# A change to a kernel

A Trainium2 kernel in raw Bass. Each change is traced through the code before it is run; then its result is given, and at the end why.

## The inputs

From the reference program:

~~~python
D_MODEL = 2048
BATCH = 1
SEQ = 512
DEPTH = 1
S5_WIDTH = D_MODEL // 4
S5_GROUP = 16
S5_GROUPS = S5_WIDTH // S5_GROUP
S5_STATE = 64
S5_DT_MIN = 1e-3
S5_DT_MAX = 1e-1
POOL_WIDTH = D_MODEL // 4
POOL_WINDOWS = (2, 4, 8, 16)
POOL_NGROUPS = len(POOL_WINDOWS)
POOL_GROUP = POOL_WIDTH // POOL_NGROUPS
GLA_HEADS = 4
GLA_V_WIDTH = D_MODEL // 2
GLA_K_WIDTH = GLA_V_WIDTH // 2
GLA_DK = GLA_K_WIDTH // GLA_HEADS
GLA_DV = GLA_V_WIDTH // GLA_HEADS
GLA_GATE_RANK = 16
GLA_TAU = 16.0
GLA_CHUNK = 64
MIX_WIDTH = S5_WIDTH + POOL_WIDTH + GLA_V_WIDTH
IN_SPLITS = (S5_WIDTH, POOL_WIDTH, GLA_K_WIDTH, GLA_K_WIDTH, GLA_V_WIDTH, GLA_GATE_RANK, GLA_V_WIDTH)
IN_WIDTH = sum(IN_SPLITS)
D_FF = 5632
CONV_WIDTH = 3
PLE_DIM = 256
EPS = 1e-6
kernel_name = "hymba_s5_pool_gla_hybrid"
~~~

The reference program's inputs, by name, type and shape:

~~~text
x: float32 [1, 512, 2048]
p: float32 [1, 1, 512, 256]
norm_mix_w: float32 [1, 2048]
w_in: float32 [1, 2048, 4112]
s5_a_re: float32 [1, 32, 64]
s5_a_im: float32 [1, 32, 64]
s5_log_dt: float32 [1, 32]
s5_b_re: float32 [1, 32, 64, 16]
s5_b_im: float32 [1, 32, 64, 16]
s5_c_re: float32 [1, 32, 16, 64]
s5_c_im: float32 [1, 32, 16, 64]
s5_d: float32 [1, 512]
s5_w_glu: float32 [1, 512, 512]
s5_b_glu: float32 [1, 512]
pool_w: float32 [1, 4, 128, 128]
pool_scale: float32 [1, 512]
gla_w_a2: float32 [1, 16, 512]
gla_b_a: float32 [1, 512]
gla_norm_w: float32 [1, 256]
w_out: float32 [1, 2048, 2048]
norm_ffn_w: float32 [1, 2048]
w_up: float32 [1, 2048, 11264]
conv_w: float32 [1, 3, 5632]
conv_b: float32 [1, 5632]
w_down: float32 [1, 5632, 2048]
norm_ple_w: float32 [1, 2048]
w_ple: float32 [1, 256, 2048]
w_pg: float32 [1, 2048, 2048]
final_norm_w: float32 [2048]
~~~

## The kernel

This version passes the check below. Parts that the changes do not touch are left out, as marked.

~~~python
from contextlib import ExitStack, contextmanager
import math
import concourse.bass as bass
from concourse import mybir
P = 128
SEQ = 512
D = 2048
KT = D // P
D_FF = 5632
FT = D_FF // P
QUARTERS = 4
QT = FT // QUARTERS
# ... lines 13 to 46 left out
FAST = FT - STD_PAIRS
PRODUCTS = 7
# ... lines 49 to 51 left out
HALF_K = KT // 2
RING = 4
BLOCK = HALF_K * P
A11, S3, S2, S1, A12, A22, S4 = range(PRODUCTS)
# ... lines 56 to 58 left out
GATES = KT // 2
# ... lines 60 to 115 left out
def build(nc, A):
    with ExitStack() as ctx:
        def sb(name, shape, dt=F32, where=ctx):
            return where.enter_context(nc.sbuf_tensor(name, shape, dt))
        def sem(name):
            return ctx.enter_context(nc.semaphore(name))
# ... lines 122 to 125 left out
        fast_x = ExitStack()
        xb = {b: sb(f"x_block{b}", [P, HALF_K, 2, HALF_T], F32R, fast_x) for b in (S1, A12, A22, S4)}
        fast_x.close()
        down_x = ExitStack()
        mid_b = [sb(f"mid_b_{h}", [P, QT, SEQ], F32R, down_x) for h in ("hi", "lo")]
        mid_raw = sb("mid_raw", [P, 2 * MID_SLOTS, SEQ], where=down_x)
        down_x.close()
        gate_x = ExitStack()
        gb = {b: sb(f"gate_block{b}", [P, HALF_K, 2, HALF_T], F32R, gate_x) for b in (A12, A22, S4, S1)}
        gate_x.close()
        ple_x = ExitStack()
        sb("ple_edge", [P, 16 * SEQ], where=ple_x)
        ple_stage = sb("ple_stage", [P, PLE_SLOTS, SEQ], where=ple_x)
        p_hi = sb("p_hi", [P, PLE_KT, SEQ], F32R, ple_x)
        sb("ple_edge_b", [P, 6 * SEQ], where=ple_x)
        p_raw = sb("p_raw", [P, PLE_KT, SEQ], where=ple_x)
        ple_x.close()
# ... lines 143 to 145 left out
        w_hi = [sb(f"w_hi{s}", [P, D], F32R) for s in range(2)]
        w_lo = [sb(f"w_lo{s}", [P, D], F32R) for s in range(2)]
        Y = sb("Y", [P, KT, SEQ])
# ... lines 149 to 155 left out
        mix = ExitStack()
        QKV = sb("QKV", [P, KT, SEQ], where=mix)
        causal = sb("causal_sb", [P, P], U32, mix)
        low_rank = sb("low_rank", [COPIES * 2 * RANK, SEQ], where=mix)
# ... lines 160 to 162 left out
        s5 = ExitStack()
        Q = [sb(f"Q{s}", [P, 2, PER_BATCH, STEPS + 1, 32], where=s5) for s in range(2)]
        intra = sb("intra", [P, PER_BATCH, P], where=s5)
        drive = [sb(f"drive{z}", [P, PER_BATCH, P], where=s5) for z in range(2)]
        y_blocks = sb("y_blocks", [P, PER_BATCH, BLOCKS], where=s5)
        s5s = sb("s5s", [P, 20, PAIRS], where=s5)
        powers = sb("powers", [P, 2, PAIRS, STEPS + 1], where=s5)
        back = sb("back", [P, 2, PAIRS, STEPS], where=s5)
        s5.close()
        gla = ExitStack()
        log_a = sb("log_a", [P, SEQ], where=gla)
        e_buf = sb("e_buf", [P, SEQ], where=gla)
        k_dec = sb("k_dec", [P, SEQ], where=gla)
        k_tok = sb("k_tok", [P, 4, P], where=gla)
        sc = sb("sc", [P, 4, P], where=gla)
        k_cross = sb("k_cross", [P, SPANS, CHUNK], where=gla)
        S = sb("S", [P, SPANS - 1, DV], where=gla)
        decay = sb("decay", [P, CHUNKS], where=gla)
        corr = sb("corr_sb", [P, POOL_TILES, 16], where=gla)
        span_decay = sb("span_decay", [P, SPANS], where=gla)
        gla.close()
        mix.close()
        outp = ExitStack()
        x_res = sb("x_res", [P, KT, SEQ], where=outp)
        outp.close()
        gate_s = ExitStack()
        for b in (A11, S3, S2):
            gb[b] = sb(f"gate_block{b}", [P, HALF_K, 2, HALF_T], F32R, gate_s)
        gate_s.close()
        fast_s = ExitStack()
        sb("edge_s", [P, 72], where=fast_s)
        for b in (S3, S2, A11):
            xb[b] = sb(f"x_block{b}", [P, HALF_K, 2, HALF_T], F32R, fast_s)
        fast_s.close()
        fast_t = ExitStack()
        sb("edge_t", [P, 72], where=fast_t)
        sb("x_block_S3_place", [P, 2 * HALF_K, HALF_T], where=fast_t)
# ... lines 200 to 205 stand in the diff
        parts_p = ExitStack()
        sb("p_edge", [P, 2 * SEQ], where=parts_p)
        p_lo = sb("p_lo", [P, PLE_KT, SEQ], F32R, parts_p)
        parts_p.close()
        conv_acc = sb("conv_acc", [P, SEQ])
        silu_g = sb("silu_g", [P, SEQ])
        val = sb("val", [P, SEQ])
# ... lines 213 to 228 left out
        first_k, second_k = slice(0, HALF_K), slice(HALF_K, KT)
# ... lines 230 to 232 left out
        x_of = {S3: T3, S2: T2, A11: B11, S1: T1, A12: B21, A22: T4, S4: B22}
# ... lines 234 to 276 left out
        lo_made = sem("lo_made")
# ... lines 278 to 362 left out
        s3_made = sem("s3_made")
        s1_in, S1_FROM = y_in[2:4], 16 * PER_BATCH
        s1_made = sem("s1_made")
        s_made = sem("s_made")
        blk_hi = sem("blk_hi")
        blk_lo = sem("blk_lo")
# ... lines 369 to 399 left out
        gb_hi, GB_HI = xb_hi_made, PRODUCTS
        gb_lo, GB_LO = xb_lo_made, PRODUCTS
        h_back, H_BACK = s5_in, 80
        raw_in, RAW_IN = {A11: x_in[0], S3: x_in[1], A12: x_in[2], A22: x_in[3]}, 16
        g_sums, G_SUMS = s_made, 2 * FAST + 1
# ... lines 405 to 424 left out
        def num(i, each, at):
            return at if i is None else each * i + at
        def ring(tensors, c, b, rows=False):
            slot = (PRODUCTS * c + b) % RING
            block = tensors[(1, 0)[slot // 2]][:, slot % 2 * BLOCK:(slot % 2 + 1) * BLOCK]
            return block.rearrange("p (k t) -> p k t", t=HALF_T) if rows and b == S1 and c else block
        def raw_block(c, b):
            gate, value = up_raw[c % 2]
            return {S3: value[:, 0:BLOCK], S2: value[:, 0:BLOCK], A11: gate[:, 0:BLOCK], S1: gate[:, 0:BLOCK] if c == 0 else s1_raw[c % 2],
# ... lines 434 to 440 stand in the diff
        def sums_made(c, b):
            return {S2: 2 * c + min(c, 1) + 1, S1: 2, S4: 2 * c + 3}[b]
        def place(c, b, part=0, width=1):
            at = {A11: 0, A12: 0, S2: 1, S1: 2, S4: 2, S3: 3, A22: 3}[b]
            return bank[(4, 0)[c % 2] + at][:, part * HALF_T:(part + width) * HALF_T]
        def mid_chunk(m):
# ... lines 447 to 449 left out
        def mid_from(q, t):
            if q == 0:
                return Y[:, HALF_K + t if t < HALF_K else t - 3, :]
# ... lines 453 to 469 left out
        def _(sp):
# ... lines 471 to 492 left out
            for n in range(IN_TILES):
# ... lines 494 to 506 left out
                src = A["w_in_g"] if n == N_G else A["w_in"][n - (n > N_G)]
                if n == 0:
                    sp.dma_start(params[:], A["params"]).then_inc(params_in, 16)
                    for g in range(len(X_GROUPS) - 1):
                        gs = slice(X_GROUPS[g], X_GROUPS[g + 1])
                        sp.dma_start(Y[:, gs, :], A["x"][:, gs, :]).then_inc(x_in[g], 16)
# ... lines 513 to 518 left out
                if n == 1:
                    sp.dma_start(ident[:], A["ident"]).then_inc(s5_in, 16)
                    sp.dma_start(iota_t, A["iota"][:, 0:BLOCKS]).then_inc(s5_in, 16)
                    for c in range(2):
                        sp.dma_start(B_in[c], A["s5_b"][:, c, :]).then_inc(s5_in, 16)
                    sp.dma_start(CM.rearrange("p z (i r) -> p z i r", r=32), A["s5_c"]).then_inc(s5_in, 16)
                    sp.dma_start(causal[:], A["causal"]).then_inc(a2_in, 16)
                    sp.dma_start(w_a2[:], A["w_a2"]).then_inc(a2_in, 16)
                if n == HEAD_SLOT + 2:
                    sp.wait_ge(y_added, S5_TILES)
                    sp.dma_start(Y[:, 12:16, :], A["w_glu"]).then_inc(glu_in, 16)
                    sp.dma_start(corr[:], A["corr"]).then_inc(a2_in, 16)
                if n == HEAD_SLOT + 5:
                    sp.wait_ge(glu_done, 4)
                    sp.dma_start(w_pool, A["w_pool"]).then_inc(wpool_in, 16)
# ... lines 534 to 536 left out
            sp.dma_start(x_res[:, 0:2, :], A["x"][:, 0:2, :]).then_inc(xres_in[0], 16)
# ... lines 538 to 541 left out
            for i in range(1, KT // 2):
# ... lines 543 to 545 left out
                sp.dma_start(x_res[:, two, :], A["x"][:, two, :]).then_inc(xres_in[i % 2], 16)
                keep_h(i - 1)
            for s in range(2):
                weights(STD0 + s, 0, A["w_up"][s], W_FULL)
            keep_h(KT // 2 - 1)
            for n in range(2, 2 * STD_PAIRS):
                weights(STD0 + n, 0, A["w_up"][n], W_FULL)
            def up_in_raw(i, c):
                src = [A["w_up"][num(i, 2 * FAST_UNROLL, 2 * (c + STD_PAIRS) + z)] for z in range(2)]
                if i is not None or c >= 2:
                    sp.wait_ge(blk_lo, num(i, FAST_UNROLL * PRODUCTS, PRODUCTS * (c - 1)))
                for z in range(2):
                    sp.dma_start(up_raw[c % 2][z], src[z]).then_inc(up_in[c % 2], 16)
                if i is not None or c:
                    if i is None and c == 1:
                        sp.wait_ge(xb_lo_made, A12 + 2)
                    sp.dma_start(s1_raw[c % 2], src[1][:, 0:BLOCK].rearrange("p (k t) -> p k t", t=HALF_T)).then_inc(s1_in[c % 2], 16)
# ... lines 563 to 572 left out
            sp.wait_ge(xb_lo_made, PRODUCTS)
            sp.wait_ge(mid_out, 16 * QT)
            sp.wait_ge(blk_lo, PRODUCTS * (FAST - 1))
            sp.dma_start(Y[:, 8:12, :], mid_dram[0:4].rearrange("t p n -> p t n")).then_inc(first_mid_in[0], 16)
            for s in range(2):
                weights(DOWN0 + s, 0, A["w_down"][s], W_DOWN, free=False)
            sp.wait_ge(blk_lo, PRODUCTS * (FAST - 1) + S1 + 1)
            sp.dma_start(Y[:, 12:16, :], mid_dram[4:8].rearrange("t p n -> p t n")).then_inc(first_mid_in[1], 16)
            sp.wait_ge(blk_lo, PRODUCTS * FAST)
            sp.dma_start(Y[:, 5:HALF_K, :], mid_dram[HALF_K:QT].rearrange("t p n -> p t n")).then_inc(first_mid_in[2], 16)
            sp.dma_start(Y[:, 0:5, :], h_dram[:, 0:5, :]).then_inc(h_in[0], 16)
            def rest_of_h():
                sp.wait_ge(mid_lo_made, QT)
                sp.dma_start(Y[:, 5:HALF_K, :], h_dram[:, 5:HALF_K, :]).then_inc(h_in[1], 16)
                sp.dma_start(Y[:, HALF_K:KT, :], h_dram[:, HALF_K:KT, :]).then_inc(h_in[2], 16)
            def mid_in_raw(m):
                first, n, at = mid_chunk(m)
                if m < MID_SLOTS:
                    sp.wait_ge(product_done, PRODUCTS * FAST)
# ... lines 592 to 603 left out
            for q in range(QUARTERS):
                for i in range(KT // 2):
                    if q < QUARTERS - 1 and i < MID_CHUNKS:
                        mid_in_raw(MID_CHUNKS * q + i)
                    for s in range(2):
                        j = KT * q + 2 * i + s
                        if j >= 2:
                            weights(DOWN0 + j, 0, A["w_down"][j], W_DOWN)
                    if q == 0 and i == 1:
                        rest_of_h()
                    if q == QUARTERS - 1 and i == 0:
                        sp.wait_ge(mid_out, 16 * FT)
                        sp.wait_ge(mid_lo_made, FT)
                        sp.dma_start(p_raw[:], A["p"]).then_inc(p_landed, 16)
                    if q == QUARTERS - 1 and i >= 2:
                        park_h(i - 2)
            for s in range(2):
                weights(PLE0 + s, 0, A["w_ple"][s], W_FULL)
            park_h(KT // 2 - 2)
            park_h(KT // 2 - 1)
            def gate_raw_in(c, b):
                if c == 0:
                    sp.wait_ge(lo_made, PLE0 + (1 if b in (S3, A22) else 2))
# ... lines 627 to 635 stand in the diff
                if n:
                    sp.wait_ge(ple_used, n)
                c = n // 2
                sp.dma_start(ple_in_use[:], ple_dram[:, 2 * c + 1 - n % 2, :]).then_inc(ple_landed, 16)
            for b in (S3, A22, A11, A12):
                gate_raw_in(0, b)
            for j in range(KT):
                sp.wait_ge(ple_out, j + 1)
                sp.dma_start(ple_dram[:, j, :], ple_stage[:, j % PLE_SLOTS, :]).then_inc(ple_sent[j % PLE_SLOTS][0], 16)
            ple_all_sent(sp)
# ... lines 646 to 664 stand in the diff
                sp.wait_ge(out_made, e + 1)
                sp.dma_start(A["out"][:, POOL_OUT, in_half(e)], Y[:, POOL_OUT, in_half(e)]).then_inc(written, 16)
            for j in OUT_ORDER:
                sp.wait_ge(*((out_pool_made, j + 1) if j < POOL_OUT else (out_made, (j + 2 if j < KT - 2 else 2 * KT - 1 - j) - POOL_OUT)))
                sp.dma_start(A["out"][:, j, :], Y[:, j, :]).then_inc(written, 16)
            sp.wait_ge(written, 16 * (KT + 1))
        @block.tensor
        def _(pe):
# ... lines 673 to 676 left out
            def rank_tile(slot, out):
                for k in range(KT):
                    w = w_hi[slot][:, COPIES * 2 * k * RANK:COPIES * 2 * (k + 1) * RANK]
# ... lines 680 to 682 left out
            def tile(slot, out, x_h, x_l, kts, before=None, front=False):
                for k in range(kts):
# ... lines 685 to 687 left out
                    last = product(out, w_hi[slot][:, ks], w_lo[slot][:, ks], x_h[:, k, :], x_l[:, k, :],
# ... lines 689 to 692 left out
            def value_tile(half, s, slot):
                for j in range(SPANS):
# ... lines 695 to 697 left out
                    for kk in range(KT // V_SLOTS):
                        k, ws = V_SLOTS * s + kk, slice(kk * SEQ, (kk + 1) * SEQ)
                        last = product(bank[V_BANKS[half][j]][:], xs_hi[:, k, js], xs_lo[:, k, js], w_hi[slot][:, ws],
                                       w_lo[slot][:, ws], k == 0, k == KT - 1, onto=True)
# ... lines 702 to 939 left out
            def fast_pair(i, c, first=False):
                for b in range(PRODUCTS):
                    pe.wait_ge(blk_lo, num(i, FAST_UNROLL * PRODUCTS, PRODUCTS * c + b + 1))
# ... lines 943 to 998 left out
            def gate_pair(c):
                for b in range(PRODUCTS):
                    pe.wait_ge(blk_lo, gate_index(c, b) + 1)
                    if c == 0:
                        pe.wait_ge(gb_lo, GB_LO + 4 * HALF_K + (LATE.index(b) + 1 if b in LATE else 0))
# ... lines 1004 to 1029 left out
            pe.wait_ge(value_sq, VALUE_SQ + GATES)
# ... lines 1031 to 1036 left out
            for j in range(4):
                if j % 2 == 0:
                    pe.wait_ge(gate_sq, GATE_SQ + GATES + j // 2)
# ... lines 1040 to 1051 left out
        def _(act):
# ... lines 1053 to 1055 left out
            def w_half(c, e=0, width=W_FULL, used=0):
                landed(act, c, e)
                act.wait_ge(tile_done, 2 * e + (c - 1 - used))
                nc.scalar.activation(w_hi[c % 2][:, 0:width], w_raw[c % 2][:, 0:width], ACT.Copy).then_inc(hi_made, 1)
            def w_half_halves(n):
                landed(act, n)
                for half in range(2):
                    hs = slice(half * D // 2, (half + 1) * D // 2)
                    nc.scalar.activation(w_hi[n][:, hs], w_raw[n][:, hs],
                                         ACT.Copy).then_inc((hi_begun, hi_made)[half], 1)
            def w_half_rank():
# ... lines 1067 to 1071 left out
                nc.scalar.activation(w[:, :, :, 0, :], raw, ACT.Copy).then_inc(hi_made, 1)
            def w_first(c):
                landed(act, c)
                nc.scalar.activation(w_hi[c % 2][:], w_raw[c % 2][:], ACT.Copy).then_inc(hi_made, 1)
# ... lines 1076 to 1112 left out
            def keep_y(c):
# ... lines 1114 to 1116 left out
                nc.scalar.activation(y_blocks[:], bank[7][:].rearrange("p (i n) -> p i n", i=PER_BATCH),
                                     ACT.Copy).then_inc(y_blocks_made, 1)
# ... lines 1119 to 1145 left out
            def head_tokens(h):
                act.wait_ge(k_turned, h + 1)
                nc.scalar.activation(k_tok[:], bank[2][:].rearrange("p (j d) -> p j d", j=4),
                                     ACT.Copy).then_inc(k_tok_made, 1)
# ... lines 1150 to 1169 left out
            def split_a2():
                act.wait_ge(a2_in, 32)
                nc.scalar.activation(w_a2_parts[:], w_a2[:], ACT.Copy).then_inc(rank_hi, 1)
            def split_g():
                act.wait_ge(evacuated, N_G + 1)
                nc.scalar.activation(g_parts[:], g_lr[:], ACT.Copy).then_inc(rank_hi, 1)
# ... lines 1176 to 1203 left out
            nc.scalar.activation(rstd[:], bank[7][:], ACT.Copy).then_inc(rstd_made, 1)
# ... lines 1205 to 1280 left out
            nc.scalar.activation(rstd[:], bank[2][:], ACT.Copy).then_inc(rstd_made, 1)
            def mid_half(q, t):
                if q == 0:
                    act.wait_ge(first_mid_in[t // 4], FIRST_MID[t // 4])
                    act.wait_ge(product_done, PRODUCTS * (FAST - 1) + S2 + 1)
                else:
                    m = MID_CHUNKS * (q - 1) + t // 2
                    act.wait_ge(mid_in[m % MID_SLOTS], 16 * (m // MID_SLOTS + 1))
                    if q == 1:
                        act.wait_ge(product_done, PRODUCTS * FAST)
                    else:
                        act.wait_ge(tile_done, DOWN0 + KT * (q - 1))
                nc.scalar.activation(mids[q % 2][0][:, t, :], mid_from(q, t), ACT.Copy).then_inc(mid_hi_made, 1)
# ... lines 1294 to 1303 left out
            def x_block_half(b, made, n):
                act.wait_ge(made, n)
                nc.scalar.activation(xb[b][:, :, 0, :], x_of[b], ACT.Copy).then_inc(xb_hi_made, 1)
            def block_half(i, c, b):
# ... lines 1308 to 1310 left out
                if b == S3:
                    act.wait_ge(*((s3_made, num(i, 16 * FAST_UNROLL, 16 * c)) if c else (first_s3_made, 1)))
# ... lines 1313 to 1318 left out
                nc.scalar.activation(ring(w_hi, c, b, True), raw_block(c, b), ACT.Copy).then_inc(blk_hi, 1)
            def keep_m1(i, c):
                act.wait_ge(product_done, num(i, FAST_UNROLL * PRODUCTS, PRODUCTS * c + A11 + 1))
                if i is not None or c:
                    act.wait_ge(u2_made, num(i, FAST_UNROLL, c))
                nc.scalar.activation(m_one, place(c, A11, 0, 2), ACT.Copy).then_inc(m1_kept, 1)
            def take_c11(i, c):
                act.wait_ge(product_done, num(i, FAST_UNROLL * PRODUCTS, PRODUCTS * c + A12 + 1))
                act.wait_ge(conv_made, num(i, FAST_UNROLL, c + STD_PAIRS))
                nc.scalar.activation(c11, place(c, A12), ACT.Copy).then_inc(m1_kept, 1)
            def fast_pair(i, c, first=False, last=False):
                block_half(i, c, S1)
                if first:
                    x_block_half(A12, x_normed, KT)
                else:
                    first_tap(i, c - 1)
                block_half(i, c, A12)
                if not first:
                    silu(i, c + STD_PAIRS - 1)
                if first:
                    x_block_half(S4, x_normed, KT)
                block_half(i, c, A22)
                keep_m1(i, c)
                block_half(i, c, S4)
# ... lines 1343 to 1345 left out
                else:
                    block_half(i, c + 1, A11)
                    block_half(i, c + 1, S3)
                take_c11(i, c)
                if not last:
                    block_half(i, c + 1, S2)
            for f in range(STD_PAIRS):
                if f < STD_PAIRS - 1:
                    w_half(STD0 + 2 * f + 2)
                if f == 1:
                    x_block_half(S3, x_summed, 1)
                    x_block_half(A11, x_normed, KT)
                if f == 2:
                    x_block_half(S2, x_summed, 3)
# ... lines 1360 to 1363 left out
            block_half(None, 0, A11)
            block_half(None, 0, S3)
            act.wait_ge(front_read, KT // 2 + 1)
            x_block_half(S1, x_summed, 2)
            x_block_half(A22, x_summed, 4)
            act.wait_ge(tile_done, DOWN0)
            block_half(None, 0, S2)
# ... lines 1371 to 1377 left out
            act.wait_ge(product_done, PRODUCTS * FAST - 2)
# ... lines 1379 to 1381 left out
            act.wait_ge(product_done, PRODUCTS * FAST)
# ... lines 1383 to 1387 left out
            def scale_h(i):
                act.wait_ge(h_kept, 16 * (KT + 2 * i + 2))
                for k in (i, i + HALF_K):
                    nc.scalar.activation(Y[:, k, :], Y[:, k, :], ACT.Identity, scale=par("ple", k)).then_inc(h_scaled, 1)
                act.wait_ge(h_scaled, H_SCALED + 2 * i + 2)
                nc.scalar.activation(gb[A11][:, i, 0, :], Y[:, i, first_t], ACT.Copy).then_inc(gb_hi, 1)
            def first_sums_half(i):
                act.wait_ge(t_made, T_MADE + 4 * i + 2)
                nc.scalar.activation(gb[S1][:, i, 0, :], sum_a, ACT.Copy).then_inc(gb_hi, 1)
                nc.scalar.activation(gb[S3][:, i, 0, :], sum_b, ACT.Copy).then_inc(gb_hi, 1)
            def second_sum_half(i):
                act.wait_ge(t_made, T_MADE + 4 * i + 3)
                nc.scalar.activation(gb[S2][:, i, 0, :], sum_a, ACT.Copy).then_inc(gb_hi, 1)
            def ple_copy(j):
                if j >= PLE_SLOTS:
                    ple_row_sent(act, j - PLE_SLOTS)
                act.wait_ge(ple_done, j + 1)
                nc.scalar.activation(ple_stage[:, j % PLE_SLOTS, :], bank[3 + j % 4][:], ACT.Copy).then_inc(ple_out, 1)
            def late_half(b, src):
                act.wait_ge(t_made, T_MADE + 4 * HALF_K)
                act.wait_ge(h_scaled, H_SCALED + KT)
                if b == S4:
# ... lines 1410 to 1421 stand in the diff
                    act.wait_ge(product_done, gate_index(c, b) - (RING - 1))
                nc.scalar.activation(ring(w_hi, FAST + c, b), gate_raw(b), ACT.Copy).then_inc(blk_hi, 1)
            for q in range(QUARTERS):
                for j in range(KT):
                    last_q = q == QUARTERS - 1
                    if last_q and j == 2:
                        act.wait_ge(p_landed, P_LANDED + 16)
                        act.wait_ge(mid_lo_made, FT)
                        for k in range(PLE_KT):
                            nc.scalar.activation(p_hi[:, k, :], p_raw[:, k, :], ACT.Copy).then_inc(p_hi_made, 1)
                    c = KT * q + j + DOWN0 + 2
                    w_half(c, width=W_DOWN if c < DOWN_END else W_FULL)
# ... lines 1434 to 1456 left out
            late_half(A12, B21)
            ple_copy(6)
            ple_copy(7)
            gate_half(0, A11)
# ... lines 1461 to 1464 left out
            late_half(A22, T4)
            for j in range(11, KT):
                ple_copy(j)
            gate_half(0, S2)
            gate_half(0, S1)
            root(2, norm4[:, 1, :], norm4[:, 0, :])
            late_half(S4, B22)
# ... lines 1472 to 1484 left out
            for c in range(GATES):
                if c:
                    gate_half(c, S1)
                gate_half(c, A12)
# ... lines 1489 to 1491 left out
                gate_half(c, A22)
                if c:
                    gate_square(c, c_gate, 2 * c - 2, h_made, gate_sq)
                if c == 0:
                    act.wait_ge(rstd_spread, 3)
                    nc.scalar.activation(rstd[:], bank[2][:], ACT.Copy).then_inc(rstd_made, 1)
                gate_half(c, S4)
                if c >= 2:
                    scale_pair(c - 2)
                if c < GATES - 1:
                    gate_half(c + 1, A11)
                    gate_half(c + 1, S3)
                    gate_half(c + 1, S2)
                else:
                    scale_pair(c - 1)
                    gate_sigmoid(GATES, c_gate, gate_ready, gate_made, in_half(0))
# ... lines 1508 to 1511 left out
            act.wait_ge(value_sq, VALUE_SQ + GATES)
# ... lines 1513 to 1515 left out
            act.wait_ge(gate_sq, GATE_SQ + GATES + 1)
            scale_out(KT - 2)
            act.wait_ge(rstd_spread, 5)
            nc.scalar.activation(rstd[:], bank[7][:], ACT.Copy).then_inc(rstd_made, 1)
        @block.vector
        def _(dve):
# ... lines 1522 to 1875 left out
            def block_rest(i, c, b):
                g = num(i, FAST_UNROLL * PRODUCTS, PRODUCTS * c + b)
                dve.wait_ge(blk_hi, g + 1)
                tt(ring(w_lo, c, b, True), raw_block(c, b), ring(w_hi, c, b, True).bitcast(F32), ALU.subtract).then_inc(blk_lo, 1)
            def first_s3():
                dve.wait_ge(up_in[0], 32)
                tt(raw_block(0, S3), raw_block(0, S3), raw_block(0, A11), ALU.add).then_inc(first_s3_made, 1)
            def sum_s2(i, c):
                dve.wait_ge(blk_lo, num(i, FAST_UNROLL * PRODUCTS, PRODUCTS * c + S3 + 1))
                tt(raw_block(c, S2), raw_block(c, A22), raw_block(c, S2), ALU.add).then_inc(s_made, 1)
            def first_s1():
                dve.wait_ge(s_made, 1)
                dve.wait_ge(blk_lo, A11 + 1)
                tt(raw_block(0, S1), raw_block(0, S2), raw_block(0, S1), ALU.subtract).then_inc(s_made, 1)
            def sum_s4(i, c):
                dve.wait_ge(s_made, num(i, 2 * FAST_UNROLL, sums_made(c, S2)))
                dve.wait_ge(blk_lo, num(i, FAST_UNROLL * PRODUCTS, PRODUCTS * c + A12 + 1))
                tt(raw_block(c, S4), raw_block(c, S4), raw_block(c, S2), ALU.add).then_inc(s_made, 1)
            def join_m(i, c):
                dve.wait_ge(m1_kept, num(i, 2 * FAST_UNROLL, 2 * c + 1))
                dve.wait_ge(product_done, num(i, FAST_UNROLL * PRODUCTS, PRODUCTS * c + S2 + 1))
# ... lines 1897 to 1903 left out
            def take_c22(i, c):
                dve.wait_ge(product_done, num(i, FAST_UNROLL * PRODUCTS, PRODUCTS * c + S1 + 1))
# ... lines 1906 to 1908 left out
                tt(c22, c22, place(c, S1, 1), ALU.subtract).then_inc(c22_made, 1)
            def begin_c21(i, c):
                dve.wait_ge(product_done, num(i, FAST_UNROLL * PRODUCTS, PRODUCTS * c + A22 + 1))
                return links.inc(tt(c21, u2, place(c, A22), ALU.subtract))
            def end_c21(i, c, begun):
                dve.wait_ge(v_link, begun)
                tt(c21, c21, place(c, A22, 1), ALU.subtract).then_inc(c21_made, 1)
            def take_c11(i, c):
                dve.wait_ge(m1_kept, num(i, 2 * FAST_UNROLL, 2 * c + 2))
                tt(c11, c11, place(c, A12, 1), ALU.add).then_inc(c11_made, 1)
            def take_c12(i, c):
                dve.wait_ge(product_done, num(i, FAST_UNROLL * PRODUCTS, PRODUCTS * c + S4 + 1))
                link(tt(c12, place(c, S4), u2, ALU.subtract))
                tt(c12, c12, place(c, S4, 1), ALU.add).then_inc(c12_made, 1)
# ... lines 1923 to 2012 left out
            def add_down(q, j):
# ... lines 2014 to 2019 left out
                if q == 0 and j == HALF_K:
# ... lines 2021 to 2030 left out
            def gate_block_rest(b, i, src, n):
                dve.wait_ge(gb_hi, GB_HI + n)
                tt(gb[b][:, i, 1, :], src, gb[b][:, i, 0, :].bitcast(F32), ALU.subtract).then_inc(gb_lo, 1)
            def first_sums(i):
                dve.wait_ge(h_scaled, H_SCALED + 2 * i + 2)
                t_sum(sum_a, Y[:, i, first_t], Y[:, i, second_t])
                t_sum(sum_b, Y[:, i + HALF_K, second_t], Y[:, i, second_t])
            def first_rests(i):
                gate_block_rest(A11, i, Y[:, i, first_t], 4 * i + 1)
                dve.wait_ge(t_made, T_MADE + 4 * i + 2)
                gate_block_rest(S1, i, sum_a, 4 * i + 2)
                gate_block_rest(S3, i, sum_b, 4 * i + 3)
                dve.wait_ge(gb_lo, GB_LO + 4 * i + 2)
                t_sum(sum_a, Y[:, i + HALF_K, second_t], sum_a, ALU.add)
            def second_rest(i):
                dve.wait_ge(t_made, T_MADE + 4 * i + 3)
                gate_block_rest(S2, i, sum_a, 4 * i + 4)
                t_sum(Y[:, i, first_t], sum_a, Y[:, i + HALF_K, first_t])
                dve.wait_ge(gb_lo, GB_LO + 4 * i + 4)
# ... lines 2050 to 2070 left out
            second_rest(6)
            first_sums(7)
            first_rests(7)
            second_rest(7)
            def late_rest(b, src):
                n = 4 * HALF_K + LATE.index(b) + 1
                dve.wait_ge(gb_hi, GB_HI + n)
                tt(gb[b][:, :, 1, :], src, gb[b][:, :, 0, :].bitcast(F32), ALU.subtract).then_inc(gb_lo, 1)
# ... lines 2079 to 2094 stand in the diff
                tt(c12, place(FAST + c, S4), gu2, ALU.subtract).then_inc(c12_made, 1)
                dve.wait_ge(c12_made, FAST + c + 1)
                tt(c12, c12, rstd[:, in_half(1)], ALU.mult).then_inc(gate_ready, 1)
            def gate_u(c):
                dve.wait_ge(product_done, gate_index(c, S2) + 1)
                sp2 = place(FAST + c, S2)
                link(nc.vector.tensor_copy(gu2, place(FAST + c, A11)))
# ... lines 2102 to 2105 left out
            def gate_c22(c):
                dve.wait_ge(product_done, gate_index(c, S1) + 1)
                if c:
                    dve.wait_ge(ss_added, SS_ADDED + 16 * (2 * c - 1))
                tt(c_value[:, in_half(1)], gu3, place(FAST + c, S1), ALU.subtract).then_inc(c22_made, 1)
            def gate_c11(c):
                dve.wait_ge(product_done, gate_index(c, A12) + 1)
                if c:
                    dve.wait_ge(ss_added, SS_ADDED + 32 * c)
                ins = tt(c_gate[:, in_half(0)], place(FAST + c, A12), rstd[:, in_half(0)], ALU.mult)
                if c == GATES - 1:
                    ins.then_inc(gate_ready, 1)
            def gate_c21(c):
                dve.wait_ge(product_done, gate_index(c, A22) + 1)
                tt(c_value[:, in_half(0)], gu2, place(FAST + c, A22), ALU.subtract).then_inc(c21_made, 1)
                dve.wait_ge(c22_made, FAST + c + 1)
                dve.wait_ge(c21_made, FAST + c + 1)
                tt(c_value, c_value, rstd[:], ALU.mult).then_inc(value_ready, 1)
            def finish_value(c):
                dve.wait_ge(value_sig, VALUE_SIG + c + 1)
# ... lines 2126 to 2152 stand in the diff
            rms_small(bank[2], 1.0 / D, var_made, root_made, diag_made, 3, c_value)
            late_rest(S4, B22)
            for c in range(GATES):
                if c:
                    gate_c12(c - 1)
                    gate_rest(c, S1)
# ... lines 2159 to 2165 stand in the diff
                    dve.wait_ge(rstd_made, 3)
                gate_rest(c, S4)
# ... lines 2168 to 2179 stand in the diff
            gate_c12(GATES - 1)
            finish_last(1)
            dve.wait_ge(sum_spread, 4)
            v, y, t = norm4[:, 0, :], norm4[:, 1, :], norm4[:, 2, :]
            ts(v, bank[5][:, 0:4], 1.0 / D, EPS, ALU.mult, ALU.add).then_inc(var_made, 1)
            dve.wait_ge(root_made, 4)
            link(newton(y, v, t))
# ... lines 2187 to 2197 left out
        def _(pool):
# ... lines 2199 to 2356 left out
            def add_in(i, c):
                gate, value = [A["w_up"][num(i, 2 * FAST_UNROLL, 2 * (c + STD_PAIRS) + z)] for z in range(2)]
                pool.wait_ge(up_in[c % 2], num(i, 32 * (FAST_UNROLL // 2), 32 * (c // 2 + 1)))
                if c > 1:
                    pool.wait_ge(s3_made, num(i, 16 * FAST_UNROLL, 16 * (c - 1)))
                pool.dma_start(raw_block(c, S3), gate[:, 0:BLOCK], accum_op=ALU.add).then_inc(s3_made, 16)
                if c:
# ... lines 2364 to 2366 left out
                    pool.dma_start(raw_block(c, S1), value[:, BLOCK:].rearrange("p (k t) -> p k t", t=HALF_T), accum_op=ALU.add).then_inc(s1_made, 16)
            for f in range(STD_PAIRS):
                keep_mid(None, f)
            add_in(None, 1)
            with pool.Fori(0, FAST_LOOPS) as i:
                for c in range(1, 1 + FAST_UNROLL):
                    add_in(i, c + 1)
                    keep_mid(i, c + STD_PAIRS - 1)
            for c in range(1 + FAST_LOOPS * FAST_UNROLL, FAST):
                if c < FAST - 1:
# ... lines 2377 to 2386 stand in the diff
                    pool.wait_ge(ss_added, SS_ADDED + 16 * n)
                if n == 0:
# ... lines 2389 to 2401 stand in the diff
                tt(Y[:, j, :], Y[:, j, :], rstd[:], ALU.mult).then_inc(out_pool_made, 1)
INPUTS = ["x", "p", "params", "ident", "corr", "iota", "causal", "s5_b", "s5_c", "w_in", "w_in_g", "w_a2", "w_glu",
          "w_pool", "w_out", "w_up", "w_down", "w_ple", "w_pg"]
def lay_out(x, p, norm_mix_w, w_in, s5_a_re, s5_a_im, s5_log_dt, s5_b_re, s5_b_im, s5_c_re, s5_c_im, s5_d,
            s5_w_glu, s5_b_glu, pool_w, pool_scale, gla_w_a2, gla_b_a, gla_norm_w, w_out, norm_ffn_w, w_up,
            conv_w, conv_b, w_down, norm_ple_w, w_ple, w_pg, final_norm_w):
    import numpy as np
# ... lines 2409 to 2427 left out
    out["w_pg"] = tiles(w_pg[0])
# ... lines 2429 to 2456 left out
def kernel(**inputs):
# ... lines 2458 to 2462 left out
    A = {n: nc.dram_tensor(f"in_{n}", arrays[n].shape, mybir.dt.from_np(arrays[n].dtype), kind="ExternalInput").ap()
         for n in INPUTS}
    A["out"] = nc.dram_tensor("out_h", (P, KT, SEQ), F32, kind="ExternalOutput").ap()
    build(nc, A)
# ... lines 2467 to 2469 left out
~~~

## The check

Each version is built for the chip and then run in the instruction-level simulator with its race detector on. The run must end, and the outputs must be finite and agree with the reference within bounds. A version can fail by a data race, a semaphore race, a deadlock, NaN or inf, wrong values, a read of memory that it has not written, or a refusal by the build. The simulator fills memory that was never written with NaN and refuses most reads of bytes that still belong to an earlier tile.

## Change 1, to the kernel above

~~~diff
--- before.py
+++ after.py
@@ -200,6 +200,9 @@
         t3 = sb("t3", [P, HALF_K, HALF_T], where=fast_t)
         fast_t.close()
         mid_a = [sb(f"mid_a_{h}", [P, QT, SEQ], F32R) for h in ("hi", "lo")]
+        sums_s = ExitStack()
+        s4_place = sb("gate_s4", [P, BLOCK], where=sums_s)
+        sums_s.close()
         sq = sb("sq", [P, SEQ])
         ss = sb("ss", [P, SEQ])
         sb("edge_p", [P, P])
@@ -434,7 +437,7 @@
                     A12: gate[:, BLOCK:], A22: value[:, BLOCK:], S4: gate[:, BLOCK:]}[b]
         def gate_raw(b):
             upper, lower = w_raw[0], w_raw[1]
-            return {A11: upper[:, 0:BLOCK], S1: upper[:, 0:BLOCK], A12: upper[:, BLOCK:], S4: upper[:, BLOCK:],
+            return {A11: upper[:, 0:BLOCK], S1: upper[:, 0:BLOCK], A12: upper[:, BLOCK:], S4: s4_place[:],
                     S3: lower[:, 0:BLOCK], S2: lower[:, 0:BLOCK], A22: lower[:, BLOCK:]}[b]
         def gate_index(c, b):
             return PRODUCTS * (FAST + c) + b
@@ -627,9 +630,9 @@
                 elif b == A11:
                     sp.wait_ge(blk_lo, gate_index(c - 1, S1) + 1)
                 elif b == S3:
-                    sp.wait_ge(g_sums, G_SUMS + 3 * c)
+                    sp.wait_ge(g_sums, G_SUMS + 4 * c)
                 else:
-                    sp.wait_ge(blk_lo, gate_index(c - 1, {A22: A22, A12: S4}[b]) + 1)
+                    sp.wait_ge(blk_lo, gate_index(c - 1, b) + 1)
                 part = slice(BLOCK, 2 * BLOCK) if b in (A12, A22) else slice(0, BLOCK)
                 sp.dma_start(gate_raw(b), A["w_pg"][2 * c + (b in (S3, A22))][:, part]).then_inc(raw_in[b], 16)
             def ple_row_in(n):
@@ -646,19 +649,22 @@
             sp.wait_ge(sq_used, 3 * KT)
             ple_row_in(0)
             sp.wait_ge(gb_lo, GB_LO + PRODUCTS * HALF_K - 3 * (HALF_K - 1))
-            for c in range(GATES):
+            def h_rows_in(c):
                 two = slice(2 * c, 2 * c + 2)
                 sp.dma_start(Y[:, two, :], h_dram[:, two, :]).then_inc(h_back, 16)
+            h_rows_in(0)
             for c in range(GATES):
                 if c:
                     ple_row_in(2 * c - 1)
                 if c < GATES - 1:
+                    gate_raw_in(c + 1, S3)
                     gate_raw_in(c + 1, A11)
+                    gate_raw_in(c + 1, A12)
                 if c:
                     ple_row_in(2 * c)
+                    h_rows_in(c)
                 if c < GATES - 1:
-                    for b in (S3, A22, A12):
-                        gate_raw_in(c + 1, b)
+                    gate_raw_in(c + 1, A22)
             sp.wait_ge(blk_lo, gate_index(GATES - 1, S1) + 1)
             sp.dma_start(w_raw[0][:, 0:SEQ], ple_dram[:, KT - 2, :]).then_inc(last_ple, 16)
             for e in range(2):
@@ -1410,12 +1416,10 @@
                     ple_all_sent(act)
                 nc.scalar.activation(gb[b][:, :, 0, :], src, ACT.Copy).then_inc(gb_hi, 1)
             def gate_half(c, b):
-                if b in raw_in and b != S3:
+                if b in (A11, A12, A22):
                     act.wait_ge(raw_in[b], RAW_IN + 16 * (c + 1))
-                if b == S3:
-                    act.wait_ge(s3_made, 16 * (FAST + c))
-                if b in (S2, S1, S4):
-                    act.wait_ge(g_sums, G_SUMS + 3 * c + {S2: 1, S1: 2, S4: 3}[b])
+                if b in (S3, S2, S1, S4):
+                    act.wait_ge(g_sums, G_SUMS + 4 * c + {S3: 1, S2: 2, S1: 3, S4: 4}[b])
                 if c == 0 and b < RING:
                     act.wait_ge(ple_done, KT if b >= 2 else PLE_PER)
                 else:
@@ -2079,16 +2083,21 @@
             def gate_rest(c, b):
                 dve.wait_ge(blk_hi, gate_index(c, b) + 1)
                 tt(ring(w_lo, FAST + c, b), gate_raw(b), ring(w_hi, FAST + c, b).bitcast(F32), ALU.subtract).then_inc(blk_lo, 1)
+            def gate_s3(c):
+                dve.wait_ge(raw_in[A11], 16 * (c + 1))
+                dve.wait_ge(raw_in[S3], RAW_IN + 16 * (c + 1))
+                tt(gate_raw(S3), gate_raw(A11), gate_raw(S3), ALU.add).then_inc(g_sums, 1)
             def gate_sums(c):
                 dve.wait_ge(raw_in[A22], RAW_IN + 16 * (c + 1))
                 dve.wait_ge(blk_lo, gate_index(c, S3) + 1)
                 tt(gate_raw(S2), gate_raw(A22), gate_raw(S2), ALU.add).then_inc(g_sums, 1)
-                dve.wait_ge(g_sums, G_SUMS + 3 * c + 1)
+                dve.wait_ge(g_sums, G_SUMS + 4 * c + 2)
+                dve.wait_ge(blk_lo, gate_index(c, A11) + 1)
                 tt(gate_raw(S1), gate_raw(S2), gate_raw(S1), ALU.subtract).then_inc(g_sums, 1)
             def gate_s4(c):
-                dve.wait_ge(blk_lo, gate_index(c, A12) + 1)
-                dve.wait_ge(g_sums, G_SUMS + 3 * c + 2)
-                tt(gate_raw(S4), gate_raw(S4), gate_raw(S2), ALU.add).then_inc(g_sums, 1)
+                dve.wait_ge(raw_in[A12], 16 * (c + 1))
+                dve.wait_ge(g_sums, G_SUMS + 4 * c + 2)
+                tt(gate_raw(S4), gate_raw(A12), gate_raw(S2), ALU.add).then_inc(g_sums, 1)
             def gate_c12(c):
                 dve.wait_ge(product_done, gate_index(c, S4) + 1)
                 c12 = c_gate[:, in_half(1)]
@@ -2126,27 +2135,29 @@
                 dve.wait_ge(ple_landed, PLE_LANDED + 16 * (2 * c + 1))
                 tt(c_value, c_value, ple_in_use[:], ALU.mult).then_inc(ple_used, 1)
                 dve.wait_ge(ple_used, 2 * c + 1)
-                dve.wait_ge(h_back, H_BACK + 16 * GATES)
+                dve.wait_ge(h_back, H_BACK + 16 * (c + 1))
                 tt(Y[:, 2 * c + 1, :], Y[:, 2 * c + 1, :], c_value, ALU.add).then_inc(value_h, 1)
             def finish_gate(c):
                 dve.wait_ge(gate_made, c + 1)
                 dve.wait_ge(ple_landed, PLE_LANDED + 16 * (2 * c + 2))
                 tt(c_gate, c_gate, ple_in_use[:], ALU.mult).then_inc(ple_used, 1)
                 dve.wait_ge(ple_used, 2 * c + 2)
-                dve.wait_ge(h_back, H_BACK + 16 * GATES)
                 tt(Y[:, 2 * c, :], Y[:, 2 * c, :], c_gate, ALU.add).then_inc(h_made, 1)
             def finish_last(e):
                 part, y = c_gate[:, in_half(e)], Y[:, KT - 2, in_half(e)]
                 dve.wait_ge(gate_made, GATES + e)
                 dve.wait_ge(last_ple, LAST_PLE + 16)
                 link(tt(part, part, w_raw[0][:, in_half(e)], ALU.mult))
+                dve.wait_ge(h_back, H_BACK + 16 * GATES)
                 tt(y, y, part, ALU.add).then_inc(h_made, 1)
             late_rest(A12, B21)
+            gate_s3(0)
             gate_rest(0, A11)
             gate_rest(0, S3)
             gate_sums(0)
             late_rest(A22, T4)
             gate_rest(0, S2)
+            gate_s4(0)
             gate_rest(0, S1)
             dve.wait_ge(ple_done, KT)
             dve.wait_ge(sum_spread, 3)
@@ -2159,7 +2170,6 @@
                 gate_rest(c, A12)
                 if c:
                     finish_gate(c - 1)
-                gate_s4(c)
                 gate_rest(c, A22)
                 gate_u(c)
                 if c == 0:
@@ -2168,12 +2178,14 @@
                 gate_c22(c)
                 if c < GATES - 1:
                     gate_rest(c + 1, A11)
+                    gate_s3(c + 1)
                     gate_rest(c + 1, S3)
                     gate_sums(c + 1)
                 gate_c11(c)
                 gate_c21(c)
                 if c < GATES - 1:
                     gate_rest(c + 1, S2)
+                    gate_s4(c + 1)
                 else:
                     finish_last(0)
                 finish_value(c)
@@ -2377,10 +2389,6 @@
                     add_in(None, c + 1)
                 keep_mid(None, c + STD_PAIRS - 1)
             keep_mid(None, FT - 1)
-            def gate_add_in(c):
-                pool.wait_ge(raw_in[S3], RAW_IN + 16 * (c + 1))
-                pool.wait_ge(s3_made, 16 * (FAST + c - 1))
-                pool.dma_start(gate_raw(S3), A["w_pg"][2 * c][:, 0:BLOCK], accum_op=ALU.add).then_inc(s3_made, 16)
             def add_squares(n, done, c_tile):
                 pool.wait_ge(done, HEADS + n // 2 + 1)
                 if n:
@@ -2389,13 +2397,9 @@
                     pool.dma_start(h_ss[:], c_tile).then_inc(ss_added, 16)
                 else:
                     pool.dma_start(h_ss[:], c_tile, accum_op=ALU.add).then_inc(ss_added, 16)
-            gate_add_in(0)
-            gate_add_in(1)
             for c in range(GATES - 1):
                 add_squares(2 * c, value_sq, c_value)
                 add_squares(2 * c + 1, gate_sq, c_gate)
-                if c + 2 < GATES:
-                    gate_add_in(c + 2)
             pool.wait_ge(scaled, POOL_OUT)
             pool.wait_ge(rstd_made, 4)
             for j in range(POOL_OUT):
~~~

### Trace

1. The hunks, in order.
- Allocation: `s4_place`, [P, BLOCK], opened and closed just before `sq` and `ss`, so it shares their bytes.
- `gate_raw`: S4 moves from `upper[:, BLOCK:]` to `s4_place`; A12 keeps `upper[:, BLOCK:]`.
- `gate_raw_in`: S3 waits `G_SUMS + 4 * c`; A22 and A12 wait for `blk_lo` of their own block of pair c-1.
- SP loop: order S3, A11, A12, h rows, A22; h rows are loaded per pair through `h_rows_in`.
- ACT `gate_half`: A11, A12, A22 wait on `raw_in`; S3, S2, S1, S4 wait on `g_sums` + 1..4.
- - DVE sums: new `gate_s3`; `gate_sums` has one wait renumbered and a new one on `blk_lo` of A11; `gate_s4` reads A12 and writes `s4_place`, with new waits.
- DVE finishes: `h_back` is waited for per pair, and removed from `finish_gate`.
- DVE order: `gate_s3` added; `gate_s4` moved to follow the S2 rest.
- Pool: `gate_add_in`, an accumulating DMA, and its calls are removed.

2. Space for `s4_place`. BLOCK = 8 * 128 = 1024 fp32, 4096 bytes per partition. `sq` and `ss` are 2048 bytes each, so the overlay covers exactly those two and does not extend the layout. Do `ple_in_use` or `h_ss` live there? Their definitions are left out. `sp.wait_ge(sq_used, 3 * KT)` before `ple_row_in(0)` makes a link between `ple_in_use` and `sq` possible, but nothing printed settles it.

3. S3's place, `lower[:, 0:BLOCK]`. Before pair c's load, S2 of pair c-1 must be finished with. Its readers are the ACT half, the DVE rest, the S1 sum and the S4 sum. The DVE rest waits for `blk_hi`, which covers ACT. `gate_s4(c - 1)` is the last reader and gives the fourth increment. For c = 1 the load waits for G_SUMS + 4, which is that increment. No early overwrite occurs here.

4. Reloads of A12 and A22. A12(c) waits for `gate_index(c - 1, A12) + 1`. `gate_s4(c - 1)` reads A12 before `gate_rest(c - 1, A12)` on DVE, and the rest follows the ACT half. A22(c) waits for the A22 rest, which follows `gate_sums`. Both reuse directions hold.

5. Now the landing side: what holds `gate_s3(0)` until A11 has landed? The lines are `dve.wait_ge(raw_in[A11], 16 * (c + 1))` and `dve.wait_ge(raw_in[S3], RAW_IN + 16 * (c + 1))`. `raw_in` is `{A11: x_in[0], S3: x_in[1], A12: x_in[2], A22: x_in[3]}` with `RAW_IN = 16`. Each `x_in[g]` has already received 16 from the load of x at the start. ACT waits for 32 for pair 0. `gate_s3(0)` waits for only 16, a value met long before the gate phase. S3's wait has the offset; A11's does not.

6. Could another chain order A11's pair-0 load before `gate_s3(0)`? DVE order is `late_rest(A12, B21)`, `gate_s3(0)`, `gate_rest(0, A11)`. The `blk_hi` wait that would carry ACT's correct wait comes one instruction too late. `late_rest` waits on `gb_hi`, and ACT runs `late_half(A12, B21)` before `gate_half(0, A11)`. SP issues S3, A22, A11, A12, so S3's landing is the landing of an earlier DMA. The Trainium skill's page on DMA says two DMAs through one engine are not ordered and that only the full semaphore count shows landed data. Thus the DMA write to `upper[:, 0:BLOCK]` and the DVE read `gate_raw(A11)` have no ordering edge.

7. Later trips of `gate_s3`. For c = 1, DVE first runs `gate_rest(1, A11)`, which waits for `blk_hi`; ACT gave that after waiting for 16 + 32 = 48 on A11. The short wait (32) is therefore harmless there, and up to c = 7 likewise. Only trip 0 is exposed for A11.

8. `gate_s4` has the same form: `dve.wait_ge(raw_in[A12], 16 * (c + 1))`. At c = 0 it is met by the x load at 16, while A12's landing makes 32. At c = 4 it waits for 80, reached when pair 3 landed; pair 4 gives 96. At c = 7 it waits for 128, and pair 7 gives 144. The old wait, `blk_lo` of `gate_index(c, A12) + 1`, carried ACT's A12 wait; it is removed. The new call stands before the A12 rest, and ACT's `gate_half(c, A12)` comes after `gate_half(c, S1)`. The g_sums wait reaches back to A22's landing through `gate_sums`, and A22 is issued after A12 in later pairs. The short `raw_in[A12]` wait in `gate_s4` does not itself cover the DMA write to `upper[:, BLOCK:]` on any pair.

9. Could the offset really be zero? ACT's `RAW_IN + 16 * (c + 1)` at c = 7 asks 144, and eight gate loads supply 128. The other 16 must come from x, or ACT would never finish. The offset is real.

10. Rewrite of `s4_place`. `gate_s4(c + 1)` follows `gate_rest(c, S4)`, and `gate_sums(c + 1)` has waited for `gate_index(c + 1, S3) + 1`, a later `blk_lo` count. Within the block chain this is safe.

11. Does the new S3 sum keep its count? `g_sums` receives S3, S2, S1, S4 per pair, four increments, and ACT expects 1, 2, 3, 4 in that order. Removing Pool's DMA also removes its `s3_made` increments; the printed `gate_half` no longer waits for them.

12. Deadlock by the per-pair h rows? `h_rows_in(c)` follows `ple_row_in(2 * c)`, which needs `ple_used` 2c from `finish_gate(c - 1)`. That needs row 2c-1, issued earlier. S3(1) needs `gate_s4(0)`; A11(1) and A12(1) need pair 0's S1 and A12 rests, all before their consumers. No cycle shows. `finish_gate(c)` follows `finish_value(c)` on DVE, whose `h_back` wait covers both rows. For pair 7, `finish_last` has its own wait for 16 * GATES.

13. Weighing. The missing `RAW_IN` leaves `gate_s3(0)` unordered with A11's load. This holds whatever the left-out definitions are. If a load were late, stale finite weights would also give wrong values, but the unordered access is met first. The possible overlap in step 2 would be a race too. The forecast is a data race, first at the A11 read of `gate_s3(0)`.

Verdict before the run: it fails with a data race (chance of passing: 4 in 100).

### Result

The version failed with a data race.

~~~text
RaceCondition: Single-core race (core 0)
READ(w_raw0) without proper synchronization with prior op WRITE(w_raw0) that updates x_in0 to 32, but this READ only waited on x_in0 >= 16. The prior op is SDMA packets on HWDGE queue of SP (qSPDynamicHW) engines 0,1,2,3,4,5,6,7,8,9,10,11,12,13,14,15 (#369 on engine 0).
Prior Instruction I-623 :  SP DMACopy wait:S[lo_made]>=123 out=[dt.float32@w_raw0_set:[[2048, 128], [1, 1024]]] in=[dt.float32@in_w_pg_set:[[2048, 128], [1, 1024]]] queue=qSPDynamicHW mode=Copy oob_is_err=True cce_op=AluOpType.bypass single_packet=False ant_dge_precooked=True  update:S[x_in0]+=16
Current Instruction I-10539 : DVE TensorTensor wait:S[x_in1]>=32 out=[dt.float32@w_raw1_set:[[2048, 128], [1, 1024]]] in=[dt.float32@w_raw0_set:[[2048, 128], [1, 1024]], dt.float32@w_raw1_set:[[2048, 128], [1, 1024]]] op=AluOpType.add  update:S[s_made]++1
~~~

## Trying a fix

Step 5 found this fault: x_in0 is `raw_in[A11]`, the required 32 is `RAW_IN + 16`, and I-10539, `gate_s3(0)`, waits for only 16 on it; the printed 32 on x_in1 is S3's wait. Step 8's A12 wait has the same slip, so both get `RAW_IN`.

~~~diff
--- before.py
+++ after.py
@@ -2085,5 +2085,5 @@
                 tt(ring(w_lo, FAST + c, b), gate_raw(b), ring(w_hi, FAST + c, b).bitcast(F32), ALU.subtract).then_inc(blk_lo, 1)
             def gate_s3(c):
-                dve.wait_ge(raw_in[A11], 16 * (c + 1))
+                dve.wait_ge(raw_in[A11], RAW_IN + 16 * (c + 1))
                 dve.wait_ge(raw_in[S3], RAW_IN + 16 * (c + 1))
                 tt(gate_raw(S3), gate_raw(A11), gate_raw(S3), ALU.add).then_inc(g_sums, 1)
@@ -2096,5 +2096,5 @@
                 tt(gate_raw(S1), gate_raw(S2), gate_raw(S1), ALU.subtract).then_inc(g_sums, 1)
             def gate_s4(c):
-                dve.wait_ge(raw_in[A12], 16 * (c + 1))
+                dve.wait_ge(raw_in[A12], RAW_IN + 16 * (c + 1))
                 dve.wait_ge(g_sums, G_SUMS + 4 * c + 2)
                 tt(gate_raw(S4), gate_raw(A12), gate_raw(S2), ALU.add).then_inc(g_sums, 1)
~~~

The waits become 32 to 144, which the x load and the gate loads supply, and no load needs the sum that waits for it. Both reads are then ordered after their landings. The remaining risk is `s4_place` over `sq` and `ss`: `gate_s4(0)` precedes the `sum_spread` wait, and `ple_in_use` may lie there. Nothing printed settles either, so passing is likely but not certain. Chance of passing: 72 in 100.

The patched version read memory that it had not written, or went out of bounds.

~~~text
RuntimeError: Attempt to read data for sbuf tensor gate_block2 (id: 65) accessed memory that's potentially conflicting with
  - gate_s4 (line 119, 
~~~

### A second try, on top of the first

The first fault is gone and another one that it hid shows. The message, cut after "line 119,", refuses a read of `gate_block2`, which is `gb[S2]`, because `gate_s4` claims some of its bytes. Both layouts likely start where `mix` did. With `HALF_T` likely 256, A11, S3 and S2 take 3 * 8 * 2 * 256 = 12288 words; the two `mid_a` tiles take 2 * 11 * 512 = 11264, and `s4_place` the next 1024: the tail of `gate_block2`, which the products still need. The change's allocation is the fault. S4 needs a place outside live blocks that leaves A12's early release alone. S2's place serves: `gate_s4` already follows the S2 rest. The write must wait for that rest and the S1 sum, and S3's reload for the S4 rest.

~~~diff
--- before.py
+++ after.py
@@ -201,7 +201,4 @@
         fast_t.close()
         mid_a = [sb(f"mid_a_{h}", [P, QT, SEQ], F32R) for h in ("hi", "lo")]
-        sums_s = ExitStack()
-        s4_place = sb("gate_s4", [P, BLOCK], where=sums_s)
-        sums_s.close()
         sq = sb("sq", [P, SEQ])
         ss = sb("ss", [P, SEQ])
@@ -438,5 +435,5 @@
         def gate_raw(b):
             upper, lower = w_raw[0], w_raw[1]
-            return {A11: upper[:, 0:BLOCK], S1: upper[:, 0:BLOCK], A12: upper[:, BLOCK:], S4: s4_place[:],
+            return {A11: upper[:, 0:BLOCK], S1: upper[:, 0:BLOCK], A12: upper[:, BLOCK:], S4: lower[:, 0:BLOCK],
                     S3: lower[:, 0:BLOCK], S2: lower[:, 0:BLOCK], A22: lower[:, BLOCK:]}[b]
         def gate_index(c, b):
@@ -631,5 +628,5 @@
                     sp.wait_ge(blk_lo, gate_index(c - 1, S1) + 1)
                 elif b == S3:
-                    sp.wait_ge(g_sums, G_SUMS + 4 * c)
+                    sp.wait_ge(blk_lo, gate_index(c - 1, S4) + 1)
                 else:
                     sp.wait_ge(blk_lo, gate_index(c - 1, b) + 1)
@@ -2097,5 +2094,6 @@
             def gate_s4(c):
                 dve.wait_ge(raw_in[A12], RAW_IN + 16 * (c + 1))
-                dve.wait_ge(g_sums, G_SUMS + 4 * c + 2)
+                dve.wait_ge(blk_lo, gate_index(c, S2) + 1)
+                dve.wait_ge(g_sums, G_SUMS + 4 * c + 3)
                 tt(gate_raw(S4), gate_raw(A12), gate_raw(S2), ALU.add).then_inc(g_sums, 1)
             def gate_c12(c):
~~~

No new tile remains, so `gate_block2` keeps its bytes. S4 overwrites S2 only after its ACT half, rest and S1 sum, and S3's reload follows S4's rest. The new risk is a cycle: SP now stops until pair c's S4 rest. ACT and DVE reach that rest before they need any block of pair c+1, and the rows it needs are issued earlier. Left-out lines and the per-pair h rows remain a risk. Chance of passing: 80 in 100.

The patched version passed the check.

The run confirms that both faults are cured in the simulator; the patched version was not run on a chip. `HALF_T` and the layouts' common start were inferred, and no run tested the A12 wait or the two `gate_s4` waits alone.

The patch gives up S4's own place: S3's reload waits for the S4 rest instead of the S4 sum, and A11 and A12 queue behind it on SP. A12's own wait still names the A12 rest, but its load stands behind S3's on SP and so is issued only after the S4 rest: contrary to the second try, S2's place does not keep A12's early release in effect. The DVE sum for S3 and the per-pair h rows stay.

## Why change 1 failed

Two rules decide the case. A wait that is to order a read after a landing on a reused semaphore must count every earlier increment as well as that landing's, unless another chain gives the order: the Trainium skill's DMA page says that only the full completion count shows that the data has landed, and that one queue does not order the writes of two DMAs. Before the change, DVE first read A11's weights in `gate_rest(0, A11)`, behind ACT's wait with its offset, and `gate_s4` waited for the A12 rest, which carried the same order. The change put a new read of A11, in pair 0, and the moved read of A12, in every pair, ahead of that cover.

On a chip. A chip could thus read stale weights; that is not run.

The second rule is one of space: closing an `ExitStack` frees bytes for the layout, not in time. A tensor placed there has to be checked against every layout over the same bytes whose data is still in use, not just against the two names that follow it. Before the change S4 was summed in A12's place, inside `w_raw`, so it took no bytes from a gate block.

The trace in hindsight. The forecast was right about the first failure, and step 5 decided it.

Step 7's counts hold: for pair 1, 32 is asked and 48 needed, with the earlier `gate_rest(1, A11)` closing the gap.

Step 8's second short wait is borne out by the code: `gate_s4` asks for 16, 80 and 128 where A12's landings make 32, 96 and 144. No run showed it alone; the patched version has `RAW_IN` there too.

Step 2 fell short. Its sum for `sq` and `ss` is right, but the overlay does not cover exactly those two: it also covers bytes of `gate_block2`. The step asked only about `ple_in_use` and `h_ss`, and not about the gate blocks of `gate_s`, laid out before. The second run named `gate_block2`. Step 13 expected a race from an overlap; what came was a refused read. Whether `ple_in_use` or `h_ss` lies there stays open. Step 13's stale values are not run.

To carry over. When a change adds a consumer wait on a reused DMA semaphore, or moves a read ahead of the wait that covered it, check that the threshold counts every increment up to the landing that the read needs, or that another chain orders that landing before the read. Compare it with the other waits on that semaphore, and test the first trip and the later ones. When it also places a tensor over others, check every closed layout over those bytes for data still in use.
